# A change to a kernel

A Trainium2 kernel in raw Bass. Each change is traced through the code before it is run; then its result is given, and at the end why.

## The inputs

From the reference program:

~~~python
D_MODEL = 1024
BATCH = 1
SEQ = 256
DEPTH = 2
N_A = DEPTH // 2
N_B = DEPTH - N_A
N_DENSE = (DEPTH + 1) // 2
N_MOE = DEPTH // 2
LA_HEADS = 8
LA_DK = 128
LA_DV = 128
QK_W = LA_HEADS * LA_DK
V_W = LA_HEADS * LA_DV
QKV_W = 2 * QK_W + V_W
A_PROJ_W = QKV_W + V_W + 2 * LA_HEADS
CONV_W = 4
CHUNK = 64
SW_HEADS = 16
SW_KV_HEADS = 4
SW_GROUP = SW_HEADS // SW_KV_HEADS
SW_HD = 64
Q_W = SW_HEADS * SW_HD
KV_W = SW_KV_HEADS * SW_HD
WINDOW = 128
BLOCK = 128
N_BUCKETS = 32
MAX_DIST = 128
D_FF = 3584
N_EXPERTS = 8
TOP_K = 2
EPS = 1e-6
NEG_INF = -1e30
kernel_name = "yoco_gdn_swa_sink_moe"
_drawn_inputs = setup_inputs
def setup_inputs(seed: int = 0) -> dict:
    key = jax.random.key(seed)
    ks = iter(jax.random.split(key, 32))
    D = D_MODEL
    def nrm(shape, scale):
        return jax.random.normal(next(ks), shape, jnp.float32) * scale
    def gain(shape):
        return 1.0 + nrm(shape, 0.02)
    x = nrm((BATCH, SEQ, D), 1.0)
    a_norm = gain((N_A, D))
    a_w_in = nrm((N_A, D, A_PROJ_W), D ** -0.5)
    a_conv = nrm((N_A, CONV_W, QKV_W), CONV_W ** -0.5)
    a_log_decay = jnp.log(jax.random.uniform(next(ks), (N_A, LA_HEADS), jnp.float32, 1.0, 16.0))
    dt = jnp.exp(jax.random.uniform(next(ks), (N_A, LA_HEADS), jnp.float32,
                                    math.log(1e-3), math.log(1e-1)))
    a_dt_bias = dt + jnp.log(-jnp.expm1(-dt))
    a_out_norm = gain((N_A, LA_DV))
    a_w_out = nrm((N_A, V_W, D), V_W ** -0.5)
    kv_norm = gain((D,))
    kv_w = nrm((D, 2 * KV_W), D ** -0.5)
    k_norm = gain((SW_HD,))
    b_norm = gain((N_B, D))
    b_w_q = nrm((N_B, D, Q_W), D ** -0.5)
    q_norm = gain((N_B, SW_HD))
    b_sinks = nrm((N_B, SW_HEADS), 1.0)
    b_w_o = nrm((N_B, Q_W, D), Q_W ** -0.5)
    rel_bias = nrm((N_BUCKETS, SW_HEADS), 0.5)
    ffn_norm = gain((DEPTH, D))
    dense_w_gate = nrm((N_DENSE, D, D_FF), D ** -0.5)
    dense_w_up = nrm((N_DENSE, D, D_FF), D ** -0.5)
    dense_w_down = nrm((N_DENSE, D_FF, D), D_FF ** -0.5)
    moe_router = nrm((N_MOE, D, N_EXPERTS), D ** -0.5)
    moe_w_gate = nrm((N_MOE, N_EXPERTS, D, D_FF), D ** -0.5)
    moe_w_up = nrm((N_MOE, N_EXPERTS, D, D_FF), D ** -0.5)
    moe_w_down = nrm((N_MOE, N_EXPERTS, D_FF, D), D_FF ** -0.5)
    return {"x": x, "a_norm": a_norm, "a_w_in": a_w_in, "a_conv": a_conv,
            "a_log_decay": a_log_decay, "a_dt_bias": a_dt_bias, "a_out_norm": a_out_norm,
            "a_w_out": a_w_out, "kv_norm": kv_norm, "kv_w": kv_w, "k_norm": k_norm,
            "b_norm": b_norm, "b_w_q": b_w_q, "q_norm": q_norm, "b_sinks": b_sinks,
            "b_w_o": b_w_o, "rel_bias": rel_bias, "ffn_norm": ffn_norm,
            "dense_w_gate": dense_w_gate, "dense_w_up": dense_w_up, "dense_w_down": dense_w_down,
            "moe_router": moe_router, "moe_w_gate": moe_w_gate, "moe_w_up": moe_w_up,
            "moe_w_down": moe_w_down}
def setup_inputs(seed=0):
    import zlib
    import numpy as np
    out = dict(_drawn_inputs(seed))
    spreads = {}
    factors = {'k_norm': 4.7, 'b_norm': 5.383, 'q_norm': 8.0, 'b_sinks': 22.081}
    for name, (base, spread) in spreads.items():
        noise = np.random.default_rng([zlib.crc32(name.encode()), seed]).standard_normal(out[name].shape)
        drawn = base * np.exp(spread * noise) if base else spread * noise
        out[name] = __import__('jax').numpy.asarray(drawn.astype(out[name].dtype))
    for name, factor in factors.items():
        out[name] = (out[name] * factor).astype(out[name].dtype)
    return out
~~~

## The kernel

This version passes the check below. Parts that the changes do not touch are left out, as marked.

~~~python
from contextlib import ExitStack
import concourse.bass as bass
from concourse import mybir
import numpy as np
F32 = mybir.dt.float32
F32R = mybir.dt.float32r
I32 = mybir.dt.int32
U32 = mybir.dt.uint32
ALU = mybir.AluOpType
ACT = mybir.ActivationFunctionType
AX = mybir.AxisListType.X
P = 128
D = 1024
KT = D // P
S = 256
TT = S // P
HEADS = 8
QKV = 3 * D
CH = 64
NCH = S // CH
UN = TT * HEADS
SW_HEADS, SW_KV, HD = 16, 4, 64
FF = 3584
FS = 512
NSL = FF // FS
EXPERTS = 8
WIN = 128
NWIN = -(-S // WIN)
ITEMS = NWIN * EXPERTS
SLOTS = 7
UNITS = 3 * NSL
HALVES = 2 * UNITS
NHB = 6
POWERS_Q = 9
AHEAD = NHB - 1
EPS = 1e-6
NEG = -1e30
N_BUCKETS, MAX_DIST = 32, 128
FL = 384
U_IN, U_OUT, U_FF = 0, 8, 10
U_KV = U_FF + 3 * NSL
U_Q, U_O = U_KV + 1, U_KV + 3
U_MOE = U_KV + 5
def g_unit(j):
    return 0 if j == 0 else 3 * j - 1
def d_unit(j):
    return 3 * j + 4 if j < NSL - 1 else 3 * NSL - 1
def ffn_sequence():
    seq = {}
    for j in range(NSL):
        seq[g_unit(j)] = ("gate", j)
        seq[g_unit(j) + 1] = ("up", j)
        seq[d_unit(j)] = ("down", j)
    return [seq[i] for i in range(3 * NSL)]
def constants():
    i = np.arange(P)
    same = (i[:, None] // CH) == (i[None, :] // CH)
    c = {
# ... lines 59 to 64 left out
        "iota_win": np.tile(np.arange(WIN), (P, 1)),
        "iota_item": np.tile(np.arange(ITEMS) // EXPERTS * WIN, (P, 1)),
        "neg_half": np.full((P, 32), -0.5),
        "iota8": np.tile(np.arange(EXPERTS), (P, 1)),
# ... lines 69 to 89 left out
    for col in range(FL):
        if ok[col]:
            table[bucket[col], col] = 1.0
        else:
            table[N_BUCKETS, col] = NEG
    return main, at, levels, table
def build(nc, x, a_norm, a_w_in, a_conv, a_log_decay, a_dt_bias, a_out_norm, a_w_out, kv_norm, kv_w,
# ... lines 97 to 99 left out
    NC_MAIN = c_main.shape[1]
    NLEV = c_levels.shape[1] // P
    with ExitStack() as ctx:
        def sb(name, shape, dt=F32):
            return ctx.enter_context(nc.sbuf_tensor(name, shape, dt))
        def sem(name):
            return ctx.enter_context(nc.semaphore(name))
# ... lines 107 to 109 left out
        BS = TT * D
# ... lines 111 to 119 left out
        HS_R, HNT_R, CBUF_R, ZBUF_R, XBUF_R = 0, 1, 2, 5, 6
# ... lines 121 to 128 left out
        bk = [ctx.enter_context(nc.psum_tensor(f"bank{i}", [P, 512], F32)) for i in range(8)]
        bias_dram = nc.dram_tensor("bias_table", (SW_HEADS, FL), F32, kind="Internal")
        def C(name, rows=P):
            a, b = at[name]
            return cst[0:rows, a:b]
        ident, ones = C("ident"), C("ones")
        def as_units(ap):
            return ap.rearrange("p (u d) -> p u d", d=P)
        def blocks(ap):
            if len(ap.shape) == 3:
                return ap.rearrange("p k (n t) -> p (k n) t", t=P)
            return ap.rearrange("p (n t) -> p n t", t=P)
        def as_kt(ap):
            return ap.rearrange("p (k t) -> p k t", t=S)
        HNT = as_kt(hnT[:, :])
        HS = hs[:, :].rearrange("p (t d) -> p t d", d=D)
        CONV = cbuf[:, :, :].rearrange("p b (m t) -> p (b m) t", t=S)
        ZT = as_kt(zbuf[:, :])
        R = [as_units(ring[:, 3 + i // 2, 4 * (i % 2):4 * (i % 2) + 4, :].rearrange("p k f -> p (k f)"))
             for i in range(8)]
        X = [as_units(xbuf[:, i, :]) for i in range(4)]
        CB = [as_units(cbuf[:, i, :]) for i in range(3)]
        HSU = as_units(hs[:, :])
        XSQ = xbuf[:, 0, :].rearrange("p (t d) -> p t d", d=D)
        LEV = hnT[:, 0:NLEV * P].rearrange("p (l c) -> p l c", c=P)
# ... lines 154 to 157 left out
        def sm(a, n):
            return small[:, a:a + n]
        DXH = as_kt(bufs_r[ZBUF_R][:, :])
        DXL = as_kt(bufs_r[HNT_R][:, :])
        DHT = [bufs_r[XBUF_R + b][:, :].rearrange("p (z i t) -> p z i t", z=2, i=4) for b in range(2)]
        DSG, DPR = (xbuf[:, 3, i * 4 * S:(i + 1) * 4 * S].rearrange("p (b t) -> p b t", b=4) for i in range(2))
        DHB = [bufs_r[i][:, :] for i in (CBUF_R, CBUF_R + 1, CBUF_R + 2, HS_R)]
        KVW = SW_KV * HD
        RBW = xbuf[0:N_BUCKETS + 1, 2, 0:SW_HEADS]
        RBT = xbuf[0:N_BUCKETS + 1, 2, SW_HEADS:SW_HEADS + FL]
        KVNT = as_kt(xbuf[:, 2, :])
        KVT = zbuf[:, 0:D].rearrange("p (t n) -> p t n", t=TT)
        KD = zbuf[:, D:2 * D].rearrange("p (t g d) -> p t g d", t=TT, g=SW_KV)
        KTD = hnT[:, 0:SW_KV * S].rearrange("p (g t) -> p g t", t=S)
        KSQ = cbuf[:, 2, 0:TT * KVW].rearrange("p (t n) -> p t n", t=TT)
        QSQ = cbuf[:, 0, :].rearrange("p (t n) -> p t n", t=TT)
        QTOK = xbuf[:, 3, :].rearrange("p (t n) -> p t n", t=TT)
        QT = as_kt(cbuf[:, 1, :])
        PR = [cbuf[:, b, :].rearrange("p (a k) -> p a k", a=8) for b in (2, 0)]
        PTR = hs[:, :].rearrange("p (b a q) -> p b a q", b=2, a=8)
        BIAS = xbuf[:, 0:2, :].rearrange("p b (a k) -> p (b a) k", k=S)
        OTOK = xbuf[:, 2, :].rearrange("p (t n) -> p t n", t=TT)
        OT = as_kt(xbuf[:, 3, :])
        PT_FILLS = [0, 2, 4, 8, 12]
        ROUTER = small[:, 280:344].rearrange("p (k n) -> p k n", n=EXPERTS)
        MASK = sm(160, 16).rearrange("p (t e) -> p t e", e=EXPERTS)
        POS, GATE = (small[:, 344 + i * TT * ITEMS:344 + (i + 1) * TT * ITEMS].rearrange("p (t e) -> p t e", t=TT)
                     for i in range(2))
        XF = xbuf[:, 0, KT * WIN:2 * KT * WIN].rearrange("p (k s) -> p k s", s=WIN)
        XH, XL = (bufs_r[XBUF_R][:, i * KT * WIN:(i + 1) * KT * WIN].rearrange("p (k s) -> p k s", s=WIN)
                  for i in range(2))
        MHT = bufs_r[XBUF_R + 1][:, 0:16 * WIN].rearrange("p (b z i s) -> p b z i s", b=2, z=2, i=4)
        MSG, MPR = xbuf[:, 2, 0:FS], xbuf[:, 2, FS:2 * FS]
        OE = [bufs_r[XBUF_R + 2][:, 0:D],
              bufs_r[XBUF_R + 1][:, 8 * WIN:8 * WIN + D]]
        GSLOT = small[:, 344 + 2 * TT * ITEMS:345 + 2 * TT * ITEMS]
        PICK, PICKW = (xbuf[:, 2, D + i * TT * WIN:D + (i + 1) * TT * WIN].rearrange("p (t s) -> p t s", t=TT)
                       for i in range(2))
        PICKT = bufs_r[XBUF_R + 2][:, D + 2 * TT * WIN:D + 2 * TT * WIN + S]
        HB = [bufs_r[i][:, :] for i in (CBUF_R, CBUF_R + 1, CBUF_R + 2, ZBUF_R, HNT_R, XBUF_R + 3)]
        EARLY = 4
        GA_FF0, GA_FF1, GA_KV, GA_B = 8, 16, 24, 32
        G_ON, G_Q, G_K = 40, 41, 42
        NORMS = [[(HNT, 0)], [(HNT, GA_FF0)], [(KVNT, GA_KV), (HNT, GA_B)], [(HNT, GA_FF1)]]
# ... lines 202 to 215 left out
            sem(n) for n in ("b_ready", "u_ready", "t_tp", "t_ready", "y_mm", "y_ready", "z_mm"))
        uw_mm, uw_ready = sem("uw_mm"), sem("uw_ready")
        ws_mm, vn_ready, ks_mm, st_ready, o_mm, o_raw, o_norm, o_tp, og_ready = (
            sem(n) for n in ("ws_mm", "vn_ready", "ks_mm", "st_ready", "o_mm", "o_raw", "o_norm", "o_tp", "og_ready"))
        wo_mm, dx_high, dx_low, d_wh, d_wl, d_used, d_out, sg_ready, pr_ready, hh_ready, ht_ready = (
            sem(n) for n in ("wo_mm", "dx_high", "dx_low", "d_wh", "d_wl", "d_used", "d_out", "sg_ready", "pr_ready",
                             "hh_ready", "ht_ready"))
        rb_one = sem("rb_one")
        rb_in, tb_mm, tb_ready, tb_out, bias_in = (sem(n) for n in ("rb_in", "tb_mm", "tb_ready", "tb_out", "bias_in"))
        kv_mm, q_mm, kvq_raw, k_scaled, rq_mm, rq_flipped, kt_tp, kt_ready, qt_tp, qt_ready = (
            sem(n) for n in ("kv_mm", "q_mm", "kvq_raw", "k_scaled", "rq_mm", "rq_flipped",
                            "kt_tp", "kt_ready", "qt_tp", "qt_ready"))
        sc_mm, sc_ready, mx_ready, ex_ready, pt_tp, pt_ready, av_mm, av_ready = (
            sem(n) for n in ("sc_mm", "sc_ready", "mx_ready", "ex_ready", "pt_tp", "pt_ready", "av_mm", "av_ready"))
        ot_tp, ot_ready, ao_mm = sem("ot_tp"), sem("ot_ready"), sem("ao_mm")
        rt_in, rt_mm, rt_ev, rt_ea, mask_ready, pos_mm, route_ready, flag_ready = (
            sem(n) for n in ("rt_in", "rt_mm", "rt_ev", "rt_ea", "mask_ready", "pos_mm", "route_ready", "flag_ready"))
        m_pick, m_gx, m_xf, m_xh, m_x, m_pt, m_pte = (
            sem(n) for n in ("m_pick", "m_gx", "m_xf", "m_xh", "m_x", "m_pt", "m_pte"))
        m_wh, m_wl, m_used = sem("m_wh"), sem("m_wl"), sem("m_used")
        m_sg, m_pr, m_tp, m_th, m_ht, m_oe, m_ol, m_y, m_h = (
            sem(n) for n in ("m_sg", "m_pr", "m_tp", "m_th", "m_ht", "m_oe", "m_ol", "m_y", "m_h"))
        stored = sem("stored")
        def cols(w, n):
            return w.rearrange("(k p) f -> p k f", p=P)[:, :, n * FS:(n + 1) * FS]
        def rows(w, n):
            return w[n * FS:(n + 1) * FS, :].rearrange("(i p) f -> p i f", p=P)
        def static_units():
            u = [("c", cols(a_w_in[0], n)) for n in range(8)]
            u += [("c", cols(a_w_out[0], n)) for n in range(2)]
            w = {"gate": dense_w_gate[0], "up": dense_w_up[0], "down": dense_w_down[0]}
            u += [("r", rows(w[k], j)) if k == "down" else ("c", cols(w[k], j)) for k, j in ffn_sequence()]
            u += [("c", cols(kv_w, 0))]
            u += [("c", cols(b_w_q[0], n)) for n in range(2)]
            u += [("c", cols(b_w_o[0], n)) for n in range(2)]
            return u
        def released(n):
            if n < U_OUT:
                return proj_mm, 2 * (n + 1)
            if n < U_FF:
                return wo_mm, 2 * (n - U_OUT + 1)
            if n < U_KV:
                return (d_used, 2 * (n - U_FF + 1)) if n < U_KV - 1 else (d_out, 4)
            if n < U_Q:
                return kv_mm, TT
            if n < U_O:
                return q_mm, TT * (n - U_Q + 1)
            return ao_mm, TT * (n - U_O + 1)
        def slot_c(s):
            return ring[:, s, :, :]
        def slot_r(s):
            return ring[:, s, :, :].rearrange("p k f -> p (k f)").rearrange("p (i f) -> p i f", f=D)
        def landed(eng, n):
            eng.wait_ge(slot_full[n % SLOTS], 16 * (n // SLOTS + 1))
        moe_w = {"gate": moe_w_gate[0], "up": moe_w_up[0], "down": moe_w_down[0]}
        def moe_src(kind, j, e):
            w = moe_w[kind][bass.ds(e, 1)]
            if kind == "down":
                return w[:, j * FS:(j + 1) * FS, :].rearrange("a (i p) f -> p (a i) f", p=P)
            return w.rearrange("a (k p) f -> p (a k) f", p=P)[:, :, j * FS:(j + 1) * FS]
        def moe_landed(eng, item, u):
            n = U_MOE + u
            eng.wait_ge(slot_full[n % SLOTS], 16 * (n // SLOTS + 1) + 16 * (UNITS // SLOTS) * item)
        def half_words(m, base):
            return ring[:, (base + m // 2) % SLOTS, 4 * (m % 2):4 * (m % 2) + 4, :].rearrange("p k f -> p (k f)")
        def half_low(m, base):
            return ring_r[(base + m // 2) % SLOTS][:, (m % 2) * BS:(m % 2 + 1) * BS]
        def g_half(j):
            return 2 * g_unit(j)
        def hidden_at(j, last):
            return HALVES - 3 if last and j == NSL - 1 else 6 * j + 5
        def t_half(j):
            return 6 * j + 5 if j < NSL - 1 else HALVES - 4
        def load(eng, kind, src, s):
            dst = slot_r(s) if kind == "r" else slot_c(s)
            eng.dma_start(dst, src).then_inc(slot_full[s], 16)
        block = ctx.enter_context(nc.Block())
        @block.sync
        def _(sp):
            units = static_units()
            sp.dma_start(h[:, :, :], x[0].rearrange("(t p) d -> p t d", p=P)).then_inc(x_in, 16)
            sp.dma_start(cst[:, :], c_main).then_inc(cst_in, 16)
            sp.dma_start(rows1, a_conv[0].rearrange("j (m p) -> (j m) p", p=P)).then_inc(par_in, 16)
            for r0, r1, src in ((0, KT, a_norm), (GA_FF0, GA_FF0 + 2 * KT, ffn_norm)):
                sp.dma_start(rows2[r0:r1, :], src.rearrange("l (m p) -> (l m) p", p=P)).then_inc(par_in, 16)
            for r0, src in ((GA_KV, kv_norm), (GA_B, b_norm[0])):
                sp.dma_start(rows2[r0:r0 + KT, :], src.rearrange("(m p) -> m p", p=P)).then_inc(par_in, 16)
            for n, (kind, src) in enumerate(units):
                if n == 1:
                    for c0, row in ((0, a_dt_bias), (8, a_log_decay), (16, b_sinks)):
                        sp.dma_start(bcv[:, c0:c0 + row.shape[1]], row[0].partition_broadcast(P)).then_inc(ba_in, 16)
                    sp.dma_start(wba, a_w_in[0].rearrange("(k p) f -> p k f", p=P)[:, :, QKV + D:QKV + D + 16]
                                 ).then_inc(ba_in, 16)
                if n >= SLOTS:
                    sp.wait_ge(*released(n - SLOTS))
                if n == U_FF:
                    sp.wait_ge(og_ready, 4)
                load(sp, kind, src, n % SLOTS)
            def expert_item(item, e, first):
                for u, (kind, j) in enumerate(ffn_sequence()):
                    n = U_MOE + u
                    if u < SLOTS and first:
                        sp.wait_ge(*released(n - SLOTS))
                    else:
                        sp.wait_ge(m_used, HALVES * item + 2 * (u - SLOTS + 1))
                    load(sp, "r" if kind == "down" else "c", moe_src(kind, j, e), n % SLOTS)
            expert_item(0, 0, True)
            with sp.Fori(1, EXPERTS) as e:
                expert_item(e, e, False)
            sp.wait_ge(flag_ready, 1)
            more = sp.value_load(flag[0:1, 0:1], min_val=0, max_val=S)
            with sp.If(more > WIN):
                with sp.Fori(1, NWIN) as w:
                    with sp.Fori(0, EXPERTS) as e:
                        expert_item(w * EXPERTS + e, e, False)
                sp.wait_ge(m_h, TT * 2 * ITEMS)
            for n in range(2):
                sp.wait_ge(m_h, TT * 2 * EXPERTS - TT * (1 - n))
                c = slice(n * FS, (n + 1) * FS)
                sp.dma_start(out[0].rearrange("(t p) d -> p t d", p=P)[:, :, c], h[:, :, c]).then_inc(stored, 16)
            sp.wait_ge(stored, 32)
        @block.gpsimd
        def _(pool):
            pool.dma_start(rows2[G_ON:G_ON + 1, :], a_out_norm).then_inc(prow_in, 16)
            for r0, src in ((G_Q, q_norm), (G_K, k_norm.rearrange("(a d) -> a d", a=1))):
                for half in range(2):
                    pool.dma_start(rows2[r0:r0 + 1, half * HD:(half + 1) * HD], src).then_inc(prow_in, 16)
            powers = [0]
            def power(ap):
                powers[0] += 1
                pool.wait_ge(pow_in, powers[0])
                pool.tensor_tensor(ap, ap, C("neg_half")[:, 0:ap.shape[1]], ALU.pow).then_inc(pow_out, 1)
            pool.wait_ge(cst_in, 16)
            power(sm(192, TT))
            power(sm(200, UN))
            power(sm(264, UN))
            pool.wait_ge(proj_mm, 16)
            pool.dma_start(hnT[:, 0:NLEV * P], c_levels).then_inc(lev_in, 16)
            for t in range(TT):
                power(sm(200 + t * HEADS, HEADS))
            pool.wait_ge(og_ready, 4)
# ... lines 357 to 374 left out
        def _(pe):
            def transpose(o, i, k=P):
                return pe.transpose(o, i, C("ident", k)[:, 0:k])
            def norm(n):
                pe.wait_ge(hs_ready, TT * (n + 1))
                for b in range(4):
                    for c in (2 * b, 2 * b + 1):
                        for t in range(TT):
                            m = transpose(bk[4 + b][:, (c % 2) * S + t * P:(c % 2) * S + (t + 1) * P],
                                          HS[:, t, c * P:(c + 1) * P])
                    m.then_inc(tp_ready, 1)
                if n != 1:
                    pe.wait_ge(hn_ready, 4 * (n + 1))
# ... lines 388 to 399 left out
            def project(f):
                u = f // 2
                if f % 2 == 0:
                    landed(pe, U_IN + u)
                if 4 <= f:
                    pe.wait_ge(conv_done, min(f - 3, 12))
                for q in range(2):
                    c0 = (2 * (f % 2) + q) * P
                    for k in range(KT):
                        m = pe.matmul(bk[f % 4][:, q * S:(q + 1) * S], slot_c(u % SLOTS)[:, k, c0:c0 + P],
                                      HNT[:, k, :], start=k == 0, stop=k == KT - 1)
                m.then_inc(proj_mm, 1)
# ... lines 412 to 438 left out
            for f in range(12):
                src, g = (R[3], R[4], R[0])[f // 4], f % 4
                if f >= 4:
                    pe.wait_ge(back_a, f - 3)
                pe.wait_ge(scaled, g + 1 if f < 8 else g + 5)
                for i in range(4):
                    m = transpose(bk[g][:, i * P:(i + 1) * P], src[:, 4 * g + i, :])
# ... lines 446 to 459 left out
            def turn(lv):
                for g in range(4):
                    pe.wait_ge(u_ready, 4 * lv + g + 1)
                    if lv == 0:
                        pe.wait_ge(attn_ready, g + 1)
                    for u in range(4 * g, 4 * g + 4):
                        m = transpose(bk[g][:, (u % 4) * P:(u % 4 + 1) * P], R[3][:, u, :])
                    m.then_inc(t_tp, 1)
# ... lines 468 to 538 left out
            norm(1)
            for m in range(HALVES):
                kind, j = ffn_sequence()[m // 2]
                pe.wait_ge(d_wl, m + 1)
                low, high = half_low(m, U_FF), DHB[m % 4]
                if kind == "down":
                    if m % 2 == 0:
                        pe.wait_ge(ht_ready, 4 * (j + 1))
                    for t in range(TT):
                        for n in range(2):
                            for i2 in range(2):
# ... lines 550 to 552 left out
                                o = bk[2 * t + n][:, :]
                                pe.matmul(o, hh, low[:, c], start=j == 0 and i == 0, stop=False)
                                pe.matmul(o, hl, high[:, c], start=False, stop=False)
                                ins = pe.matmul(o, hh, high[:, c], start=False, stop=j == NSL - 1 and i == 3)
                            if m == HALVES - 1:
                                ins.then_inc(d_out, 1)
                    if m == HALVES - 1:
                        continue
                else:
                    q = kind == "up"
                    for i in range(4):
                        if kind == "gate" and m % 2 == 0 and j > 0:
                            pe.wait_ge(pr_ready, 4 * (j - 1) + i + 1)
                        o = bk[4 + i][:, q * S:(q + 1) * S]
                        for k4 in range(4):
                            k = 4 * (m % 2) + k4
                            if m < 2 and i == 0 and k % 2 == 0:
                                pe.wait_ge(dx_low, k // 2 + 1)
                            c = slice(k4 * FS + i * P, k4 * FS + (i + 1) * P)
# ... lines 572 to 599 left out
            for b in range(4):
                pe.wait_ge(kvq_raw, 4 if b < 2 else 6)
                for c in (2 * b, 2 * b + 1):
                    for t in range(TT):
# ... lines 604 to 608 left out
            def scores(b):
                n, hb = b // 2, b % 2
                k0, kw = (0, P) if n == 0 else (0, 2 * P)
                if b >= 1:
                    pe.wait_ge(sc_ready, b)
# ... lines 614 to 682 left out
            def gather(item):
                pe.wait_ge(m_pick, item + 1)
                for q in range(2):
                    for c in range(4 * q, 4 * q + 4):
                        for t in range(TT):
                            m = pe.matmul(bk[4 + q][:, (c % 4) * WIN:(c % 4 + 1) * WIN], HS[:, t, c * P:(c + 1) * P],
                                          PICK[:, t, :], start=t == 0, stop=t == TT - 1)
                    m.then_inc(m_gx, 1)
            def gather_pick(item):
                pe.wait_ge(m_pick, item + 1)
                for t in range(TT):
                    transpose(bk[7][0:WIN, t * P:(t + 1) * P], PICK[:, t, :])
                for t in range(TT):
                    m = pe.matmul(bk[7][0:WIN, S:S + 1], PICKW[:, t, :], ones[:, 0:1], start=t == 0, stop=t == TT - 1)
                m.then_inc(m_pt, 1)
            def combine(item, last):
                pe.wait_ge(m_pte, item + 1)
                pe.wait_ge(m_ht, NSL * item + NSL)
                for n in range(2):
                    pe.wait_ge(m_ol, 2 * item + n + 1)
                    if n == 1 and not last:
                        pe.wait_ge(m_xf, 2 * (item + 1) + 2)
                    for t in range(TT):
                        for z in range(2):
                            ins = pe.matmul(bk[6 - 2 * n + t][:, :], PICKT[0:WIN, t * P:(t + 1) * P],
                                            OE[z][0:WIN, n * FS:(n + 1) * FS], start=z == 0, stop=z == 1)
                        ins.then_inc(m_y, 1)
            def expert(item, pending=False, last=False):
                zeroth = isinstance(item, int) and item == 0
                pe.wait_ge(m_x, 2 * item + 2)
                for m in range(HALVES):
                    kind, j = ffn_sequence()[m // 2]
                    pe.wait_ge(m_wl, HALVES * item + m + 1)
                    low = half_low(m, U_MOE)
                    high = HB[m % NHB]
                    if kind == "down":
                        if m % 2 == 0:
                            pe.wait_ge(m_ht, NSL * item + j + 1)
                        if j == 0 and m % 2 == 0 and not zeroth:
                            pe.wait_ge(m_ol, 2 * item)
                        for i2 in range(2):
                            i = 2 * (m % 2) + i2
                            hh, hl = (MHT[:, j % 2, z, i, :] for z in range(2))
                            for n in range(2):
                                c = slice(i2 * D + n * FS, i2 * D + (n + 1) * FS)
                                o = bk[n][0:WIN, :]
                                pe.matmul(o, hh, low[:, c], start=j == 0 and i == 0, stop=False)
                                pe.matmul(o, hl, high[:, c], start=False, stop=False)
                                ins = pe.matmul(o, hh, high[:, c], start=False, stop=j == NSL - 1 and i == 3)
                    else:
                        o = bk[2 + 2 * (j % 2) + (kind == "up")][0:WIN, :]
                        if kind == "gate" and m % 2 == 0:
                            if not (zeroth and j < 2):
                                pe.wait_ge(m_pr, NSL * item + j - 1)
                            if j == 1 and not zeroth:
                                pe.wait_ge(m_h, 4 * item)
                        for k4 in range(4):
# ... lines 740 to 745 left out
                    ins.then_inc(m_used, 1)
                    if m == 1 and pending:
                        combine(item - 1, False)
                    if m == 2 and pending:
                        pe.wait_ge(m_h, 4 * item - 2)
                        gather_pick(item)
                    if m == HALVES - 5 and not last:
                        pe.wait_ge(m_pr, NSL * item + NSL - 1)
                        gather(item + 1)
                    for j in range(NSL):
                        if t_half(j) == m:
                            pe.wait_ge(m_pr, NSL * item + j + 1)
                            if j == 0 and not zeroth:
                                pe.wait_ge(m_h, 4 * item)
                            elif j > 0:
                                pe.wait_ge(m_ht, NSL * item + j)
                            for i in range(4):
                                ins = transpose(bk[6][:, i * WIN:(i + 1) * WIN], MPR[0:WIN, i * P:(i + 1) * P], WIN)
# ... lines 764 to 781 left out
        def _(act):
            count = [0]
            def then(ins):
                count[0] += 1
                ins.then_inc(a_seq, 1)
                act.wait_ge(a_seq, count[0])
            def norm(n):
                for b in (1, 3):
                    act.wait_ge(tp_ready, 4 * n + b + 1)
                    for dst, g0 in NORMS[n]:
                        for c in (2 * b, 2 * b + 1):
                            last = act.activation(dst[:, c, :], bk[4 + b][:, (c % 2) * S:(c % 2 + 1) * S], ACT.Copy,
                                                  scale=gcol[:, g0 + c:g0 + c + 1])
                    last.then_inc(hn_ready, 1)
# ... lines 796 to 817 left out
            def z_out(f):
                act.wait_ge(proj_mm, f + 1)
                act.activation(ZT[:, 2 * (f - 12):2 * (f - 12) + 2, :],
                               bk[f % 4][:, :].rearrange("p (m t) -> p m t", t=S), ACT.Silu).then_inc(z_done, 1)
# ... lines 822 to 851 left out
            for f in range(8):
                g = f // 2
                act.wait_ge(uw_mm, f + 1)
                dst, b = (HSU, 4 + g) if f % 2 == 0 else (CB[0], g)
                act.activation(dst[:, 4 * g:4 * g + 4, :], bk[b][:, :].rearrange("p (u c) -> p u c", c=P),
                               ACT.Copy).then_inc(uw_ready, 1)
# ... lines 858 to 864 left out
            def dense_high(m):
                if m % 2 == 0:
                    landed(act, U_FF + m // 2)
                if m == 3:
                    act.wait_ge(tp_ready, 8)
                if m >= 4:
                    act.wait_ge(d_used, m - 3)
                act.activation(DHB[m % 4], half_words(m, U_FF), ACT.Copy).then_inc(d_wh, 1)
# ... lines 873 to 876 left out
            for b in range(4):
                act.activation(DXH[:, 2 * b:2 * b + 2, :], HNT[:, 2 * b:2 * b + 2, :], ACT.Copy).then_inc(dx_high, 1)
            for m in range(3, HALVES):
                dense_high(m)
                for j in range(NSL):
                    if m == g_half(j) + 6:
                        act.wait_ge(d_used, g_half(j) + 4)
# ... lines 884 to 903 left out
                act.activation(KTD[:, 2 * b:2 * b + 2, :], bk[6 + b][:, :].rearrange("p (g t) -> p g t", t=S), ACT.Copy,
                               scale=gcol[:, G_K:G_K + 1]).then_inc(kt_ready, 1)
            for b in range(4):
                n = b // 2
                kw = (n + 1) * P
                act.wait_ge(mx_ready, b + 1)
                for a in range(8):
                    act.activation(PR[b % 2][:, a, 0:kw], PR[b % 2][:, a, 0:kw], ACT.Exp,
                                   bias=sm(80 + a, 1), accum_out=sm(96 + 8 * (b % 2) + a, 1))
                act.activation(sm(112 + 8 * (b % 2), 8), sm(88, 8), ACT.Exp).then_inc(ex_ready, 1)
                for f in range(PT_FILLS[b], PT_FILLS[b + 1]):
                    kb, q = (f - PT_FILLS[b]) // 2, f % 2
                    act.wait_ge(pt_tp, f + 1)
                    if f == PT_FILLS[b] and b >= 1:
                        act.wait_ge(av_mm, b)
                    act.activation(PTR[:, kb, 4 * q:4 * q + 4, :], bk[4 + q][:, :].rearrange("p (u c) -> p u c", c=P),
                                   ACT.Copy).then_inc(pt_ready, 1)
            for b in (1, 3):
                act.wait_ge(ot_tp, b + 1)
                act.activation(blocks(OT[:, 2 * b:2 * b + 2, :])[:, :, ::-1], blocks(bk[b][:, :]),
                               ACT.Copy).then_inc(ot_ready, 1)
            def high_w(item, m, first=False):
                if m % 2 == 0:
                    moe_landed(act, item, m // 2)
                if not (first and m < NHB):
                    act.wait_ge(m_used, HALVES * item + m - NHB + 1)
                act.activation(HB[m % NHB], half_words(m, U_MOE), ACT.Copy).then_inc(m_wh, 1)
            for m in range(EARLY):
                high_w(0, m, True)
            norm(3)
            act.wait_ge(rt_ev, 1)
            act.activation(sm(2, 2), sm(0, 2), ACT.Exp).then_inc(rt_ea, 1)
            def high_x(item):
                for q in range(2):
                    act.wait_ge(m_xf, 2 * item + q + 1)
                    act.activation(XH[:, 4 * q:4 * q + 4, :], XF[:, 4 * q:4 * q + 4, :], ACT.Copy
                                   ).then_inc(m_xh, 1)
            def high_h(item, j):
                act.wait_ge(m_tp, NSL * item + j + 1)
                if j >= 2:
                    act.wait_ge(m_used, HALVES * item + 2 * d_unit(j - 2) + 2)
                act.activation(MHT[:, j % 2, 0, :, :], bk[6][:, 0:4 * WIN].rearrange("p (i s) -> p i s", i=4), ACT.Copy
                               ).then_inc(m_th, 1)
            def pick_t(item, first=False):
                act.wait_ge(m_pt, item + 1)
                if not first:
                    act.wait_ge(m_y, 4 * item)
                act.activation(GSLOT[0:WIN, :], bk[7][0:WIN, S:S + 1], ACT.Copy)
                act.activation(PICKT[0:WIN, :], bk[7][0:WIN, 0:S], ACT.Copy).then_inc(m_pte, 1)
            def start(item, first=False):
                high_x(item)
                pick_t(item, first)
                for m in range(EARLY if first else 0, AHEAD):
                    high_w(item, m, first)
            def expert(item, first=False, last=False, pending=False):
                for m in range(AHEAD, HALVES + AHEAD):
                    if m < HALVES:
                        high_w(item, m, first)
                    elif not last:
                        high_w(item + 1, m - HALVES)
                    if m == AHEAD + 3 and pending:
                        pick_t(item)
                    for j in range(NSL):
                        if m == hidden_at(j, last):
                            act.wait_ge(m_used, HALVES * item + g_half(j) + 2)
                            if j == 0 and not first:
                                act.wait_ge(m_y, 4 * item)
                            elif j > 0:
                                act.wait_ge(m_pr, NSL * item + j)
                            act.activation(MSG[0:WIN, :], bk[2 + 2 * (j % 2)][0:WIN, :], ACT.Silu).then_inc(m_sg, 1)
                        if m == 6 * j + 9 and j < NSL - 1:
                            high_h(item, j)
                    if m == HALVES + 1 and not last:
                        high_x(item + 1)
                    if m == HALVES + 2:
                        high_h(item, NSL - 1)
                act.wait_ge(m_used, HALVES * item + HALVES)
                act.wait_ge(m_pte, item + 1)
                for n in range(2):
                    act.activation(OE[0][0:WIN, n * FS:(n + 1) * FS], bk[n][0:WIN, :], ACT.Copy,
                                   scale=GSLOT[0:WIN, :]).then_inc(m_oe, 1)
            act.wait_ge(rt_mm, 1)
            start(0, first=True)
            expert(0, first=True)
            with act.Fori(1, EXPERTS - 1) as e:
                expert(e, pending=True)
            expert(EXPERTS - 1, last=True, pending=True)
            act.wait_ge(flag_ready, 1)
            more = act.value_load(flag[0:1, 0:1], min_val=0, max_val=S)
            with act.If(more > WIN):
                with act.Fori(EXPERTS, ITEMS) as e:
                    start(e)
                    expert(e, last=True)
        @block.vector
        def _(dve):
            count = [0]
            powers = [0]
            def then(ins):
                count[0] += 1
                ins.then_inc(v_seq, 1)
                dve.wait_ge(v_seq, count[0])
            def bc(ap, n):
                return ap.unsqueeze(2).to_broadcast([P, ap.shape[1], n])
            def over(ap, m):
                return ap.unsqueeze(1).to_broadcast([P, m, ap.shape[1]])
            def power_start(ap, eps):
                powers[0] += 1
                dve.tensor_scalar(ap, ap, float(eps), None, ALU.add).then_inc(pow_in, 1)
            def power(ap, eps):
                power_start(ap, eps)
                dve.wait_ge(pow_out, powers[0])
            def squares(t, sq=HS):
                return dve.tensor_tensor_reduce(out=sq[:, t, :], in0=h[:, t, :], in1=h[:, t, :], scale=1.0, scalar=0.0,
                                                op0=ALU.mult, op1=ALU.add, accum_out=sm(192 + t, 1))
            def norm_in(n, last):
                then(last)
                power(sm(192, TT), D * EPS)
                if n == 0:
                    dve.wait_ge(par_t, 1)
                for t in range(TT):
                    dve.tensor_scalar(HS[:, t, :], h[:, t, :], sm(192 + t, 1), float(D) ** 0.5, ALU.mult, ALU.mult
                                      ).then_inc(hs_ready, 1)
            def norm_out(n):
                for b in (0, 2):
                    dve.wait_ge(tp_ready, 4 * n + b + 1)
                    for dst, g0 in NORMS[n]:
                        for c in (2 * b, 2 * b + 1):
                            last = dve.tensor_scalar(dst[:, c, :], bk[4 + b][:, (c % 2) * S:(c % 2 + 1) * S],
                                                     gcol[:, g0 + c:g0 + c + 1], None, ALU.mult)
                    last.then_inc(hn_ready, 1)
            def add_to_h(b, t, n):
                hh = h[:, t, n * FS:(n + 1) * FS]
                return dve.tensor_tensor(hh, hh, bk[b][:, :], ALU.add)
            dve.wait_ge(x_in, 16)
            for t in range(TT):
                last = squares(t, sq=XSQ)
            norm_in(0, last)
            dve.wait_ge(par_t, 1)
            dve.tensor_copy(cw[:, :], bk[0][:, 0:96])
            dve.tensor_copy(gcol[:, :], bk[0][:, 128:171]).then_inc(gcol_ready, 1)
            dve.wait_ge(gcol_ready, 1)
# ... lines 1045 to 1047 left out
            def u2(a):
                return sm(a, UN).rearrange("p (t h) -> p t h", h=HEADS)
# ... lines 1050 to 1160 left out
            for i in range(NCH):
# ... lines 1162 to 1169 left out
                if i < NCH - 1:
                    for b in range(2):
# ... lines 1172 to 1175 left out
                        for hh in range(4 * b, 4 * b + 4):
                            c0 = (hh % 4) * P
                            if i == 0:
                                last = dve.tensor_copy(state[:, hh, :], src[:, c0:c0 + P])
                            else:
                                last = dve.scalar_tensor_tensor(
                                    out=state[:, hh, :], in0=state[:, hh, :],
# ... lines 1183 to 1205 left out
            def dense_low(m):
                dve.wait_ge(d_wh, m + 1)
                dve.tensor_tensor(half_low(m, U_FF), half_words(m, U_FF), DHB[m % 4], ALU.subtract).then_inc(d_wl, 1)
# ... lines 1209 to 1219 left out
            for b in range(4):
                dve.wait_ge(dx_high, b + 1)
                kk = slice(2 * b, 2 * b + 2)
                dve.tensor_tensor(DXL[:, kk, :], HNT[:, kk, :], DXH[:, kk, :], ALU.subtract).then_inc(dx_low, 1)
            for m in range(3, HALVES):
                dense_low(m)
                for j in range(NSL):
                    if m == g_half(j) + 6:
                        for i in range(4):
# ... lines 1229 to 1237 left out
            for t in range(TT):
# ... lines 1239 to 1242 left out
                if t == 0:
                    dve.wait_ge(d_used, HALVES - 1)
                last = squares(t)
            norm_in(2, last)
# ... lines 1247 to 1317 left out
            def low_w(item, m):
                dve.wait_ge(m_wh, HALVES * item + m + 1)
                dve.tensor_tensor(half_low(m, U_MOE), half_words(m, U_MOE), HB[m % NHB], ALU.subtract).then_inc(m_wl, 1)
            for m in range(EARLY):
# ... lines 1322 to 1357 left out
            for t in range(TT):
                last = dve.scalar_tensor_tensor(out=GATE[:, t, 0:EXPERTS], in0=hot[:, 1, t, :], scalar=sm(6 + t, 1),
                                                in1=GATE[:, t, 0:EXPERTS], op0=ALU.mult, op1=ALU.add)
            then(last)
            dve.wait_ge(pos_mm, 1)
            pos = sm(144, 16).rearrange("p (t e) -> p t e", e=EXPERTS)
            dve.reduce_max(sm(8, 1), bk[1][:, 16:24], AX)
            then(dve.tensor_scalar(sm(144, 16), bk[1][:, 0:16], 1.0, None, ALU.add))
            dve.tensor_copy(flag[0:1, 0:1], small[0:1, 8:9])
            then(dve.tensor_tensor(pos, pos, MASK, ALU.mult))
            then(dve.tensor_scalar(sm(144, 16), sm(144, 16), -1.0, None, ALU.add))
            base = C("iota_item").rearrange("p (w e) -> p w e", e=EXPERTS)
            for t in range(TT):
                for w in range(NWIN):
                    last = dve.tensor_tensor(POS[:, t, w * EXPERTS:(w + 1) * EXPERTS], pos[:, t, :], base[:, w, :],
                                             ALU.subtract)
                    if w:
                        last = dve.tensor_copy(GATE[:, t, w * EXPERTS:(w + 1) * EXPERTS], GATE[:, t, 0:EXPERTS])
            last.then_inc(flag_ready, 1)
            dve.wait_ge(flag_ready, 1)
            def pick(item):
                for t in range(TT):
                    dve.tensor_scalar(PICK[:, t, :], C("iota_win"), POS[:, t, bass.ds(item, 1)], None, ALU.is_equal)
                    last = dve.tensor_scalar(PICKW[:, t, :], C("iota_win"), POS[:, t, bass.ds(item, 1)],
                                             GATE[:, t, bass.ds(item, 1)], ALU.is_equal, ALU.mult)
                last.then_inc(m_pick, 1)
            def gathered(item):
                for q in range(2):
                    dve.wait_ge(m_gx, 2 * item + q + 1)
                    dve.tensor_tensor(XF[:, 4 * q:4 * q + 4, :],
                                      bk[4 + q][:, 0:4 * WIN].rearrange("p (c s) -> p c s", s=WIN),
                                      bc(gcol[:, GA_FF1 + 4 * q:GA_FF1 + 4 * q + 4], WIN), ALU.mult).then_inc(m_xf, 1)
            def low_x(item, q):
                dve.wait_ge(m_xh, 2 * item + q + 1)
                cs = slice(4 * q, 4 * q + 4)
                dve.tensor_tensor(XL[:, cs, :], XF[:, cs, :], XH[:, cs, :], ALU.subtract).then_inc(m_x, 1)
            def hidden(item, j):
                dve.wait_ge(m_sg, NSL * item + j + 1)
                if j > 0:
                    dve.wait_ge(m_tp, NSL * item + j)
                dve.wait_ge(m_used, HALVES * item + g_half(j) + 4)
                dve.tensor_tensor(MPR[0:WIN, :], MSG[0:WIN, :], bk[3 + 2 * (j % 2)][0:WIN, :], ALU.mult
                                  ).then_inc(m_pr, 1)
            def low_h(item, j):
                dve.wait_ge(m_th, NSL * item + j + 1)
                dve.tensor_tensor(MHT[:, j % 2, 1, :, :], bk[6][:, 0:4 * WIN].rearrange("p (i s) -> p i s", i=4),
                                  MHT[:, j % 2, 0, :, :], ALU.subtract).then_inc(m_ht, 1)
            def start(item, first=False):
                pick(item)
                gathered(item)
                for q in range(2):
                    low_x(item, q)
                for m in range(EARLY if first else 0, AHEAD):
                    low_w(item, m)
            def combined(item):
                for n in range(2):
                    for t in range(TT):
                        dve.wait_ge(m_y, 4 * item + 2 * n + t + 1)
                        add_to_h(6 - 2 * n + t, t, n).then_inc(m_h, 1)
            def expert(item, last=False, pending=False):
                for m in range(AHEAD, HALVES + AHEAD):
                    if m < HALVES:
                        low_w(item, m)
                    elif not last:
                        low_w(item + 1, m - HALVES)
                    if m == AHEAD and pending:
                        combined(item - 1)
                    for j in range(NSL):
                        if m == hidden_at(j, last):
                            hidden(item, j)
                        if m == 6 * j + 9 and j < NSL - 1:
                            low_h(item, j)
                    if m == HALVES // 2 and not last:
                        dve.wait_ge(m_pt, item + 1)
                        pick(item + 1)
                    if m == HALVES - 1 and not last:
                        gathered(item + 1)
                    if m == HALVES + 1:
                        if not last:
                            for q in range(2):
                                low_x(item + 1, q)
                        low_h(item, NSL - 1)
                for n in range(2):
                    dve.wait_ge(m_oe, 2 * item + n + 1)
                    c = slice(n * FS, (n + 1) * FS)
                    dve.scalar_tensor_tensor(out=OE[1][0:WIN, c], in0=bk[n][0:WIN, :], scalar=GSLOT[0:WIN, :],
                                             in1=OE[0][0:WIN, c], op0=ALU.mult, op1=ALU.subtract).then_inc(m_ol, 1)
                if last:
                    combined(item)
            start(0, first=True)
            expert(0)
            with dve.Fori(1, EXPERTS - 1) as e:
                expert(e, pending=True)
            expert(EXPERTS - 1, last=True, pending=True)
            more = dve.value_load(flag[0:1, 0:1], min_val=0, max_val=S)
            with dve.If(more > WIN):
                with dve.Fori(EXPERTS, ITEMS) as e:
                    start(e)
                    expert(e, last=True)
_INS = ["x", "a_norm", "a_w_in", "a_conv", "a_log_decay", "a_dt_bias", "a_out_norm", "a_w_out", "kv_norm", "kv_w",
        "k_norm", "b_norm", "b_w_q", "q_norm", "b_sinks", "b_w_o", "rel_bias", "ffn_norm", "dense_w_gate",
        "dense_w_up", "dense_w_down", "moe_router", "moe_w_gate", "moe_w_up", "moe_w_down"]
def kernel(**inputs):
    import numpy as _np
    import concourse.bacc as _bacc
    from concourse import mybir as _mybir
    from concourse.bass_utils import run_bass_kernel_spmd as _run
    nc = _bacc.Bacc("TRN2", target_bir_lowering=False, num_devices=1)
    main, at, levels, table = constants()
    arrays = {f"in_{n}": _np.ascontiguousarray(inputs[n]) for n in _INS}
    arrays.update(c_main=main, c_levels=levels, c_table=table)
    args = [nc.dram_tensor(n, a.shape, _mybir.dt.from_np(a.dtype), kind="ExternalInput").ap()
            for n, a in arrays.items()]
    out = nc.dram_tensor("out_dram", (1, S, D), _mybir.dt.float32, kind="ExternalOutput").ap()
    build(nc, *args, out, at)
    r = _run(nc, [arrays], core_ids=[0])
    return r.results[0]["out_dram"]
~~~

## The check

Each version is built for the chip and then run in the instruction-level simulator with its race detector on. The run must end, and the outputs must be finite and agree with the reference within bounds. A version can fail by a data race, a semaphore race, a deadlock, NaN or inf, wrong values, a read of memory that it has not written, or a refusal by the build. The simulator fills memory that was never written with NaN and refuses most reads of bytes that still belong to an earlier tile.

## Change 1, to the kernel above

~~~diff
--- before.py
+++ after.py
@@ -283,7 +283,7 @@
         def g_half(j):
             return 2 * g_unit(j)
         def hidden_at(j, last):
-            return HALVES - 3 if last and j == NSL - 1 else 6 * j + 5
+            return HALVES - 3 if last and j == NSL - 1 else 6 * j + 4
         def t_half(j):
             return 6 * j + 5 if j < NSL - 1 else HALVES - 4
         def load(eng, kind, src, s):
@@ -971,7 +971,7 @@
                             elif j > 0:
                                 act.wait_ge(m_pr, NSL * item + j)
                             act.activation(MSG[0:WIN, :], bk[2 + 2 * (j % 2)][0:WIN, :], ACT.Silu).then_inc(m_sg, 1)
-                        if m == 6 * j + 9 and j < NSL - 1:
+                        if m == 6 * j + 7 and j < NSL - 1:
                             high_h(item, j)
                     if m == HALVES + 1 and not last:
                         high_x(item + 1)
@@ -1425,7 +1425,7 @@
                     for j in range(NSL):
                         if m == hidden_at(j, last):
                             hidden(item, j)
-                        if m == 6 * j + 9 and j < NSL - 1:
+                        if m == 6 * j + 7 and j < NSL - 1:
                             low_h(item, j)
                     if m == HALVES // 2 and not last:
                         dve.wait_ge(m_pt, item + 1)
~~~

### Trace

1. The diff, hunk by hunk.
 - Hunk 1: `hidden_at` returns `6 * j + 4` instead of `6 * j + 5`, except for the last slice of a `last` item. It places `hidden` on both the scalar and vector queues: MSG, MPR, banks 2 to 5, semaphores m_sg and m_pr.
 - Hunk 2: on the scalar queue `high_h(item, j)` moves from `m == 6 * j + 9` to `6 * j + 7`: MHT high, bank 6, m_tp and m_th.
 - Hunk 3: on the vector queue `low_h(item, j)` moves the same way: MHT low, bank 6, m_th and m_ht.

2. Constants: NSL = 7, UNITS = 21, HALVES = 42, NHB = 6, AHEAD = 5. The units run gate0, up0, gate1, up1, down0, gate2, and so on. Halves are therefore gate0 0-1, up0 2-3, gate1 4-5, up1 6-7, down0 8-9. For j ≥ 1, `g_half(j)` is 6j-2.

3. Hunk 1, middle trip, j = 3, m = 22. The scalar queue waits m_used ≥ 18 (gate half 17 done), and the vector queue waits m_used ≥ 20 (up half 19 done). Half 19 needs m_wl 20, and `low_w` up to 22 has already been issued ahead of it. Does the earlier place ask for a half not yet fed? No: `low_w(item, m)` stands before the j loop and m exceeds 19. Closed for j = 3.

4. Hunk 1, last trip, j = 6. A non-last item gives m = 40, a last one 39. Both lie in `range(AHEAD, HALVES + AHEAD)`, which is 5 to 46. Closed.

5. Hunk 1, first trip, j = 0. `hidden_at(0, last)` is now 4. Does any loop visit m = 4? Both expert functions run `for m in range(AHEAD, HALVES + AHEAD)`, which begins at 5. The old value 5 was exactly the first trip. The test `if m == hidden_at(j, last)` is never true for j = 0. Do the `start` functions make up for it? The scalar one calls `high_x`, `pick_t` and `high_w` for m = 4 on the first item; the vector one calls `pick`, `gathered`, `low_x` and `low_w`. Neither issues the Silu or the multiply. Slice 0 thus loses both its m_sg and its m_pr increments.

6. Consequence on the tensor queue, item 0. `zeroth` is true, so gates 0 and 1 skip the m_pr wait. Halves 0 to 5 can run once m_wl reaches 6. After half 5, `t_half(0) == 5`, so `pe.wait_ge(m_pr, NSL * item + j + 1)` asks for m_pr ≥ 1. The only increments of m_pr in the printed lines are in the vector engine's `hidden`.

7. Vector queue, item 0. `low_w` runs for m = 5, 6 and 7 as m_wh permits. At m = 7 the moved test holds for j = 0 (6·0 + 7), so `low_h(0, 0)` waits m_th ≥ 1. The next `hidden`, j = 1, stands at m = 10, behind that wait.

8. Scalar queue, item 0. At m = 5 `high_w` has no m_used wait; m = 6 needs m_used ≥ 1 and m = 7 needs ≥ 2, both reached. At m = 7 `high_h(0, 0)` waits m_tp ≥ 1. The increment of m_tp belongs to the tensor engine's transposes, whose tail is left out, but they stand after the wait of step 6. So m_tp stays 0.

9. The cycle: tensor waits m_pr, vector waits m_th, scalar waits m_tp. The scalar increment of m_th follows its m_tp wait. Even without hunks 2 and 3, the scalar queue's `hidden` for j = 1 at m = 10 would wait m_pr ≥ 1 and never pass. The sync queue only loads weights and then waits on m_used, so it supplies none of these.

10. Hunks 2 and 3 for j ≥ 1, briefly. `high_h(3)` at m = 25 waits m_tp ≥ 4, and the transposes come after half 23, whose low words were issued before. The scalar wait m_used ≥ 2·d_unit(1)+2 = 16 protects the MHT buffer. No fault in this movement by itself.

11. Could something fail earlier? Up to half 5 no new access is issued; one activation and one multiply are merely absent, so MSG and MPR are not touched early. The left-out parts of `expert` lie around the matmul and transpose tails and hold no visible m_pr source.

12. Weighing: the dropped slice 0 is certain on every schedule and stops item 0 before any output is stored. The forecast is a hang, with the tensor engine stuck at m_pr ≥ 1, rather than wrong values.

Verdict before the run: it deadlocks (chance of passing: 2 in 100).

### Result

The version deadlocked.

~~~text
DeadlockException: Deadlock detected!
simulate(): machine quiescent with 45 timeline(s) still parked — deadlock:
  core 0 I-167: parked on SemWait { wait: SyncWait { sync_type: semaphore, id: 217, ant_name: Some("m_used"), wait_mode: sem_ge_imm, wait_value: Some(8), wait_reg: None }, receive_overhead_ns: 0 }
  core 0 I-3805: parked on SemWait { wait: SyncWait { sync_type: semaphore, id: 219, ant_name: Some("m_pr"), wait_mode: sem_ge_imm, wait_value: Some(1), wait_reg: None }, receive_overhead_ns: 29 }
~~~

## Trying a fix

Step 5 found it: `hidden_at(0, last)` is 4, below `AHEAD` = 5, so slice 0 is skipped. The message's `m_pr` line parks at 1. Its `m_used` line parks at 8; that is a separate wait, consistent with a sync load of unit 10 of item 0. A repair must supply slice 0's visit.

~~~diff
--- before.py
+++ after.py
@@ -284,5 +284,5 @@
             return 2 * g_unit(j)
         def hidden_at(j, last):
-            return HALVES - 3 if last and j == NSL - 1 else 6 * j + 4
+            return HALVES - 3 if last and j == NSL - 1 else max(6 * j + 4, AHEAD)
         def t_half(j):
             return 6 * j + 5 if j < NSL - 1 else HALVES - 4
~~~

Slice 0 returns to m = 5 on both queues, ahead of the moved `high_h` and `low_h` at m = 7; later slices keep 6j+4. The new risk is `high_h(item, 0)` now preceding `pick_t` at m = 8, but the tensor queue reaches the slice 0 transposes without waiting for that item's `m_pte`. Counts of `m_sg` and `m_pr` become seven per item again, and the buffer waits travel with the moved calls. A pass is expected, with left-out lines the main doubt. Chance of passing: 92 in 100.

The patched version passed the check.

The pass confirms that giving slice 0 its visit at m = 5 removes the deadlock, and that hunks 2 and 3 at `6 * j + 7` hold alongside it; the patched version was not run on a chip, and neither moved hunk was run alone. The patch cures the fault. It gives up hunk 1's earlier place for slice 0 only, since m = 4 is no trip of the `expert` loops. Slices 1 to 6 keep the change's places.

## Why change 1 failed

A test against an index outside its loop's range emits nothing; the loops over `m` and `j` are plain Python loops, unrolled when the kernel is built. Before the change, `6 * j + 5` for j = 0 equalled `AHEAD`, the first trip of both `expert` loops, so the Silu and the multiply were emitted.

A chip would hang too, since the increment is missing from the program itself; the Trainium skill's page "Debugging Trainium Hangs" names unsatisfiable semaphore waits as a cause.

The trace in hindsight. The forecast of a hang was right. Step 5 decided it, and steps 6 to 8 follow the halt correctly.

Step 9 is false in one clause: "the scalar queue's `hidden` for j = 1 at m = 10 would wait m_pr ≥ 1". Without hunks 2 and 3, `high_h(item, 0)` at m = 9 waits m_tp ≥ 1 first, so that queue does not reach m = 10. The deadlock stands either way.

Step 8 rested on the left-out transpose tail for m_tp. Step 10's clearance of the moves to `6 * j + 7` agrees with the pass of the patched version, which keeps both.

To carry over. When a scheduling index inside an unrolled loop is moved earlier, compare its value for the first slice with the loop's start: here `6 * j + 4` fell below `AHEAD`, and the work and its semaphore increment were never emitted.
